# A change to a kernel

A Trainium2 kernel in Tile. Each change is traced through the code before it is run; then its result is given, and at the end why.

## The inputs

From the reference program:

~~~python
D_MODEL = 1024
BATCH = 1
SEQ = 256
DEPTH = 2
N_MIXERS = 2
N_ATTN_LAYERS = (DEPTH + 1) // 2
N_SSM_LAYERS = DEPTH // 2
D_FF = 2816
ATTN_HEADS = 16
ATTN_HEAD_DIM = 64
KV_RANK = 256
IDX_HEADS = 8
IDX_HEAD_DIM = 64
TOPK_MAX = 256
Q_BLOCK = 128
ATTN_Q_DIM = ATTN_HEADS * ATTN_HEAD_DIM
ATTN_IN = ATTN_Q_DIM + KV_RANK + IDX_HEADS * IDX_HEAD_DIM + IDX_HEAD_DIM + IDX_HEADS
SSM_INNER = 2 * D_MODEL
SSM_HEAD_DIM = 64
SSM_HEADS = SSM_INNER // SSM_HEAD_DIM
SSM_GROUPS = 4
SSM_STATE = 128
SSM_CONV = 4
SSM_CHUNK = 128
SSM_CONV_DIM = SSM_INNER + 2 * SSM_GROUPS * SSM_STATE
SSM_IN = SSM_INNER + SSM_CONV_DIM + SSM_HEADS
DEEPNORM_ALPHA = (2.0 * DEPTH) ** 0.25
DEEPNORM_BETA = (8.0 * DEPTH) ** -0.25
LN_EPS = 1e-5
RMS_EPS = 1e-6
kernel_name = 'hybrid_dsa_ssd_macaron_deepnorm'
~~~

The reference program's inputs, by name, type and shape:

~~~text
x: float32 [1, 256, 1024]
ln_g: float32 [2, 3, 1024]
ln_b: float32 [2, 3, 1024]
ffn1_w_in: float32 [2, 1024, 5632]
ffn1_w_out: float32 [2, 2816, 1024]
ffn2_w_in: float32 [2, 1024, 5632]
ffn2_w_out: float32 [2, 2816, 1024]
attn_w_in: float32 [1, 1024, 1864]
attn_kv_norm: float32 [1, 256]
attn_w_uk: float32 [1, 16, 64, 256]
attn_w_uv: float32 [1, 16, 256, 64]
attn_w_out: float32 [1, 1024, 1024]
ssm_w_in: float32 [1, 1024, 5152]
ssm_conv_w: float32 [1, 4, 3072]
ssm_conv_b: float32 [1, 3072]
ssm_dt_bias: float32 [1, 32]
ssm_a_log: float32 [1, 32]
ssm_d: float32 [1, 32]
ssm_norm_g: float32 [1, 2048]
ssm_w_out: float32 [1, 2048, 1024]
~~~

## The kernel

This version passes the check below. Parts that the changes do not touch are left out, as marked.

~~~python
from contextlib import ExitStack
import numpy as np
import concourse.bass as bass
import concourse.tile as tile
from concourse import mybir
from concourse._compat import with_exitstack
from concourse.masks import make_identity
F32 = mybir.dt.float32
F32R = mybir.dt.float32r
AF = mybir.ActivationFunctionType
ALU = mybir.AluOpType
AX = mybir.AxisListType
D = 1024
SEQ = 256
DEPTH = 2
DK = D // 128
FF = 2816
NJ = FF // 128
HEADS = 16
HD = 64
KVR = 256
IH = 8
TOPK = 64
INNER = 2048
SH = 32
SG = 4
ALPHA = (2.0 * DEPTH) ** 0.25
LN_EPS = 1e-5
RMS_EPS = 1e-6
MASKED = -1e30
TAKEN = -3e38
OQ, OC, OQI, OKI, OWI = 0, 1024, 1280, 1792, 1856
OZ, OXS, OB, OCC, ODT = 0, 2048, 4096, 4608, 5120
NA_ATTN = KVR + IH + HD
class Plan:
    def __init__(self):
        self.raws, self.forms = [], []
    def raw(self, a):
        self.raws.append(a)
        return len(self.raws) - 1
    def form(self, r):
        self.forms.append((r, None, False))
        return r
    def append(self, a):
        return self.form(self.raw(a))
    def sum(self, r, other, dma=False):
        self.forms.append((r, other, dma))
WIDE = 2
LAG = 6
FIRST = (8, 12, 16)
SEVEN = (4, 8, 12, 16)
MOST = 2500
def ffn_steps(seven):
    steps, j, o = [], 2 * WIDE, 0
    while j < NJ:
        kind, n = ('S', 4) if j in seven else ('R', 1)
        j += n
        outs = list(range(o, min(o + 4, max(o, j - LAG))))
        o += len(outs)
        steps.append((kind, j - n, outs))
    assert o == NJ - LAG, o
    return steps
def ffn_units(ws, wi, wo, wide, lag, seven, last=True):
    def colblk(c0):
        return wi[:, c0:c0 + 128]
    def ktile(blk):
        n = blk.shape[1]
        return blk.reshape(DK, 128, n).transpose(1, 0, 2)
    def out_unit(j):
        ws.append(wo[j * 128:(j + 1) * 128])
    for w in range(wide):
        j = 2 * w
        blk = np.concatenate([wi[:, j * 128:(j + 2) * 128], wi[:, FF + j * 128:FF + (j + 2) * 128]], axis=1)
        t = ktile(blk)
        for k in range(0, DK, 2):
            ws.append(t[:, k:k + 2].reshape(128, -1))
    def quarter(j, kh):
        blk = np.concatenate([wi[:, j * 128:(j + 2) * 128], wi[:, FF + j * 128:FF + (j + 2) * 128]], axis=1)
        t = ktile(blk)
        return [t[:, k:k + 2].reshape(128, -1) for k in (4 * kh, 4 * kh + 2)]
    for kind, j, outs in ffn_steps(seven):
        if kind == 'S':
            few = len(outs) < 4
            outs = [None] * (4 - len(outs)) + outs
            def out():
                o = outs.pop(0)
                if o is not None:
                    out_unit(o)
            b11 = [ws.append(a) for a in quarter(j, 0)]
            b12 = [ws.raw(a) for a in quarter(j + 2, 0)]
            for i in range(2):
                ws.sum(b11[i], b12[i])
            out()
            b22 = [ws.raw(a) for a in quarter(j + 2, 1)]
            if not few:
                for r in b22:
                    ws.form(r)
            for i in range(2):
                ws.sum(b11[i], b22[i])
            if few:
                for r in b22:
                    ws.form(r)
            out()
            for i in range(2):
                ws.sum(b12[i], b22[i], True)
            b21 = [ws.append(a) for a in quarter(j, 1)]
            out()
            for i in range(2):
                ws.sum(b11[i], b21[i], j < seven[-1] or last)
            out()
        else:
            ws.append(ktile(colblk(j * 128)).reshape(128, -1))
            ws.append(ktile(colblk(FF + j * 128)).reshape(128, -1))
            for o in outs:
                out_unit(o)
    for j in range(NJ - lag, NJ):
        out_unit(j)
def a_units(ws, blk, per):
    t = blk.reshape(DK, 128, -1).transpose(1, 0, 2)
    for k in range(0, DK, per):
        n = min(per, DK - k)
        ws.append(t[:, k:k + n].reshape(128, -1))
def b_units(ws, wi, c0, n):
    for c in range(c0, c0 + n * 128, 128):
        ws.append(wi[:, c:c + 128].reshape(DK, 128, 128).transpose(1, 0, 2).reshape(128, -1))
def attn_units(ws, wi, uk, uv, wo):
    blk = np.concatenate([wi[:, OC:OC + KVR], wi[:, OWI:OWI + IH], wi[:, OKI:OKI + HD]], axis=1)
    a_units(ws, blk, 3)
    a_units(ws, wi[:, OQI:OQI + 512], 2)
    b_units(ws, wi, OQ, 4)
    ukt = uk.transpose(2, 0, 1).reshape(KVR, HEADS * HD)
# ... lines 132 to 139 left out
    def zcol(g):
        return wi[:, OZ + g * 512:OZ + (g + 1) * 512]
    def out(g, k0, k1):
        for k in range(4 * g + k0, 4 * g + k1):
            ws.append(wo[k * 128:(k + 1) * 128])
    def xs(g, i0, i1):
        b_units(ws, wi, OXS + g * 512 + i0 * 128, i1 - i0)
# ... lines 147 to 160 left out
WARM = 3
FILL = 2
def all_units(v):
    ws = Plan()
    ffn_units(ws, v['ffn1_w_in'][0], v['ffn1_w_out'][0], WIDE, LAG, FIRST)
    attn_units(ws, v['attn_w_in'][0], v['attn_w_uk'][0], v['attn_w_uv'][0], v['attn_w_out'][0])
    ffn_units(ws, v['ffn2_w_in'][0], v['ffn2_w_out'][0], WIDE, LAG, SEVEN, False)
    ffn_units(ws, v['ffn1_w_in'][1], v['ffn1_w_out'][1], WIDE, LAG, SEVEN, False)
    ssd_units(ws, v['ssm_w_in'][0], v['ssm_w_out'][0])
    ffn_units(ws, v['ffn2_w_in'][1], v['ffn2_w_out'][1], WIDE, LAG, SEVEN, False)
    return ws
class Weights:
    def __init__(self, nc, raw_tile, split_pool, src, widths, forms, slots, raws):
        self.nc, self.raw_tile, self.sp, self.src = nc, raw_tile, split_pool, src
        self.widths, self.forms, self.slots, self.raws = widths, forms, slots, raws
# ... lines 176 to 194 left out
    def parts(self, u):
        w = self.widths[self.forms[u][0]]
        return [(0, w // 2), (w // 2, w // 2)] if u == 0 else [(0, w)]
    def load(self):
        r = self.loaded
        w = self.widths[r]
        t = self.raw_tile("raw")
        for c, n in self.parts(0) if r == 0 else [(0, w)]:
            self.nc.sync.dma_start(t[:, c:c + n], bass.AP(tensor=self.src.tensor, offset=self.offs[r] + c,
                                                          ap=[[w, 128], [1, n]]))
        self.raw[r] = t
        self.loaded += 1
    def used(self, r):
        self.uses[r] -= 1
        if not self.uses[r]:
            self.raw.pop(r)
            self.dead += 1
    def owe(self, cols):
        self.debt += cols
    def product(self):
        self.debt = max(self.debt - 2400, 0)
    def add(self, u):
        r, other, _ = self.forms[u]
        self.nc.gpsimd.dma_start(self.raw[r], self.raw[other], accum_op=ALU.add)
        self.used(other)
        self.added.add(u)
        self.adds.remove(u)
    def early(self):
        for u in self.adds[:8]:
            r, other, _ = self.forms[u]
            form, use = self.prior[u]
            if max(r, other) < self.loaded and max(form, -1) < self.made and form not in self.late \
                    and (use is None or use < self.summed):
                self.add(u)
    def sum(self):
        u = self.summed
        r, other, dma = self.forms[u]
        while self.loaded <= max(r, other or 0):
            self.load()
        if other is not None and u not in self.added:
            held = [i for i, v in enumerate(self.late) if self.forms[v][0] == r]
            if held:
# ... lines 237 to 244 left out
    def sums(self, ahead=2):
        self.early()
        while self.summed < min(self.n, self.made + ahead):
            u = self.summed
            form = self.prior[u][0]
            if self.forms[u][1] is not None and u not in self.added and (form >= self.made or form in self.late):
                return
            self.sum()
        self.early()
    def make(self, between=None):
# ... lines 255 to 260 left out
        h = self.sp.tile([128, 1024], F32R, name=f"wh{u}", tag="wh", bufs=self.slots)
        lo = self.sp.tile([128, 1024], F32R, name=f"wl{u}", tag="wl", bufs=self.slots)
# ... lines 263 to 282 left out
    def lows(self, keep=0):
        while len(self.late) > max(keep, 0):
            u = self.late.pop(0)
            h, lo = self.hl[u]
            r = self.forms[u][0]
            raw = self.raw[r]
            for c, n in self.parts(u):
                s = slice(c, c + n)
                if u in self.scale:
                    self.nc.vector.scalar_tensor_tensor(lo[:, s], raw[:, s], self.scale[u], h[:, s].bitcast(F32),
# ... lines 293 to 297 left out
    def prefetch(self):
        while self.loaded < self.nraw and self.loaded < self.dead + self.raws:
            self.load()
    def highs(self, n=1):
        while n and self.made < self.n and self.made < self.done + self.slots:
            self.make()
            n -= 1
    def pump(self, n=1, now=False, most=None, sums=True):
        now = now or not self.defer
        if not now:
            self.lows()
        while n and self.made < self.n and self.made < self.done + self.slots:
            if most is not None and self.debt > most and self.made > self.done + 5:
                break
            self.make()
# ... lines 313 to 317 left out
    def get(self, u):
        while self.made <= u:
            assert self.made < self.done + self.slots, (u, self.done)
            self.make()
        if u in self.late:
            self.lows(len(self.late) - 1 - self.late.index(u))
        return self.hl[u]
    def retire(self, upto):
        for u in [u for u in self.hl if u < upto]:
            self.free(u)
    def free(self, u):
        self.hl.pop(u)
        self.done += 1
def head_banks(n, per, base=0):
    return [[base + b + p + 2 * i for i in range(per)] for b in range(0, n, 2 * per) for p in range(2)]
def bcast_rows(ap, off, n):
    return bass.AP(tensor=ap.tensor, offset=ap.offset + off, ap=[[0, 128], [1, n]])
@with_exitstack
def trunk_kernel(ctx: ExitStack, tc: tile.TileContext, widths, forms, x, ln_g, ln_b, wts, kvg, convp,
                 dt_bias, a_log, d_skip, norm_g, out):
    nc = tc.nc
    SLOTS, RAWS = 10, 4
    consts = ctx.enter_context(tc.tile_pool(name="consts", bufs=1))
    ring = ctx.enter_context(tc.tile_pool(name="ring", bufs=1))
    wk = ctx.enter_context(tc.tile_pool(name="wk", bufs=1))
    dram = ctx.enter_context(tc.tile_pool(name="dram", bufs=1, space=bass.MemoryType.DRAM))
    psum = ctx.enter_context(tc.tile_pool(name="psum", bufs=1, space=bass.MemoryType.PSUM))
    ctx.enter_context(tc.manual_schedule())
    cnt = [0]
    def nm(s):
        cnt[0] += 1
        return f"{s}_{cnt[0]}"
    def f4(s):
        return wk.tile([128, 1024], F32, name=nm(s), tag="f4", bufs=12)
    def f2(s):
        return wk.tile([128, 512], F32, name=nm(s), tag="f2", bufs=9)
    def f1(s):
        return wk.tile([128, 256], F32, name=nm(s), tag="f1", bufs=6)
    def r2(s):
        return wk.tile([128, 512], F32R, name=nm(s), tag="r2", bufs=10)
    def tiny(s, n=32):
        return wk.tile([128, n], F32, name=nm(s), tag=f"tiny{n}", bufs=14 if n == 32 else 4)
    def consts_w(s):
        return wk.tile([128, 64], F32, name=nm(s), tag="sp" + s, bufs=1)
    def pmm():
        return psum.tile([128, 512], F32, name=nm("pmm"), tag="pmm", bufs=2)
    spare = [0]
    def pspare(n):
        spare[0] = (spare[0] + 1) % (n + 2)
        if spare[0] < 2:
            return pmm()
        a, b = divmod(spare[0] - 2, 2)
        return psum.tile([128, 512], F32, name=nm("psp"), tag=f"acc{a}{b}", bufs=1)
    def ptr():
        return psum.tile([128, 512], F32, name=nm("ptr"), tag="ptr", bufs=2)
    W = Weights(nc, f4, ring, wts, widths, forms, SLOTS, RAWS)
    xs_ = [consts.tile([128, D], F32, name=f"x{t}") for t in range(2)]
    def load_x(eng, t, hf):
        c = slice(hf * 512, (hf + 1) * 512)
        eng.dma_start(xs_[t][:, c], x[0, t * 128:(t + 1) * 128, c])
    for t in range(2):
        load_x(nc.scalar, t, 0)
    for _ in range(2):
# ... lines 381 to 383 left out
    for _ in range(2):
        W.load()
    half = consts.tile([128, 1], F32, name="half")
    nc.vector.memset(half, 0.5)
    nc.scalar.activation(half, half, AF.Silu)
    ident = consts.tile([128, 128], F32, name="ident")
    make_identity(nc, ident)
    warm = ptr()
    def warm_up(n):
        for i in range(n):
            nc.tensor.transpose(warm[:, (i % 4) * 128:(i % 4 + 1) * 128], ident, ident)
    warm_up(10)
    tri = consts.tile([128, 128], F32, name="tri")
# ... lines 397 to 399 left out
    after = consts.tile([128, 128], F32, name="after")
    nc.gpsimd.memset(after, 1.0)
    nc.gpsimd.affine_select(after, after, pattern=[[-1, 128]], compare_op=ALU.is_gt, fill=0.0,
                            base=0, channel_multiplier=1)
    cbias = consts.tile([128, 128], F32, name="cbias")
# ... lines 405 to 407 left out
    mhalf = consts.tile([128, 1], F32, name="mhalf")
    nc.gpsimd.memset(mhalf, -0.5)
    kvg_sb = consts.tile([128, 2], F32, name="kvg_sb")
    nc.gpsimd.dma_start(kvg_sb, kvg)
    convp_sb = consts.tile([128, 5, 24], F32, name="convp_sb")
    nc.gpsimd.dma_start(convp_sb, convp)
    dtb = consts.tile([128, SH], F32, name="dtb")
    nc.gpsimd.dma_start(dtb, bcast_rows(dt_bias, 0, SH))
    al = consts.tile([128, SH], F32, name="al")
    nc.gpsimd.dma_start(al, bcast_rows(a_log, 0, SH))
    ng_sb = consts.tile([128, 16], F32, name="ng_sb")
    nc.gpsimd.dma_start(ng_sb, norm_g)
    dsk = consts.tile([128, SH], F32, name="dsk")
    nc.gpsimd.dma_start(dsk, bcast_rows(d_skip, 0, SH))
    def rsqrt_pool(src):
        n = src.shape[1]
        o = tiny("rs")
        nc.gpsimd.tensor_tensor(o[:, :n], src, mhalf.to_broadcast([128, n]) if n > 1 else mhalf, op=ALU.pow)
        return o[:, :n]
    def split_psum(H, L, ps):
        nc.scalar.copy(H, ps)
        nc.vector.tensor_sub(L, ps, H.bitcast(F32))
    def mm3(ps, lh, ll, rh, rl, first, last, on=False):
        nc.tensor.matmul(ps, lh, rh, start=first, stop=False, skip_group_check=on)
        nc.tensor.matmul(ps, lh, rl, start=False, stop=False, skip_group_check=on)
        nc.tensor.matmul(ps, ll, rh, start=False, stop=last, skip_group_check=on)
    class XT:
        def __init__(self, ff=False):
            self.ff, self.ps, self.forms = ff, {}, {}
            self.HL = wk.tile([128, DK, 2 * SEQ], F32R, name=nm("xT"), tag="xT", bufs=1)
            self.H, self.L = self.HL[:, :, :SEQ], self.HL[:, :, SEQ:]
        def fill(self, t, hfs=(0, 1)):
            for hf in hfs:
                if self.ff:
                    ps = self.ps[t, hf] = psum.tile([128, 512], F32, name=nm("pxT"), tag=f"acc{t}{hf}", bufs=1)
                else:
                    ps = ptr()
                for i in range(4):
                    k = 4 * hf + i
                    nc.tensor.transpose(ps[:, i * 128:(i + 1) * 128], xs_[t][:, k * 128:(k + 1) * 128], ident)
                sl = (slice(None), slice(4 * hf, 4 * hf + 4), slice(t * 128, (t + 1) * 128))
                split_psum(self.H[sl], self.L[sl], ps.rearrange("p (k t) -> p k t", k=4))
        def sums(self, i):
# ... lines 451 to 453 left out
            def high(name, o):
                self.forms[name] = [wk.tile([128, 512], F32R, name=nm("xf"), tag="f2", bufs=9) for _ in range(2)]
                nc.scalar.copy(self.forms[name][0], o)
            def low(name, o):
                nc.vector.tensor_sub(self.forms[name][1], o, self.forms[name][0].bitcast(F32))
# ... lines 459 to 479 left out
        def side(self, name):
            if name in self.forms:
                H, L = self.forms[name]
                return lambda k: (H[:, k * 128:(k + 1) * 128], L[:, k * 128:(k + 1) * 128])
            t, c = int(name[1]) - 1, int(name[2]) - 1
            sl = slice(t * 128, (t + 1) * 128)
            return lambda k: (self.H[:, 4 * c + k, sl], self.L[:, 4 * c + k, sl])
    def load_ln(i):
        g, b = f4("lng"), f4("lnb")
        nc.gpsimd.dma_start(g, bcast_rows(ln_g, i * D, D))
        nc.gpsimd.dma_start(b, bcast_rows(ln_b, i * D, D))
        return g, b
    def layernorm(t, acc, c, gb, store=False, rest=None, mid=None, pre=None):
# ... lines 493 to 495 left out
        def add(c0, c1, a):
            nc.vector.scalar_tensor_tensor(x_[:, c0:c1], a, c / ALPHA, x_[:, c0:c1], op0=ALU.mult, op1=ALU.add)
        w = D // 2 if rest is None else D // 4
        n = D // w
        for i in range(n):
            if i * w % 512 == 0:
                add(i * w, i * w + 512, acc[i * w // 512])
            if rest is not None and i == n - 1:
                add(i * w, D, rest)
            if pre and i == n - 1:
                pre()
            nc.vector.bn_stats(st[:, i * 6:i * 6 + 6], x_[:, i * w:(i + 1) * w])
# ... lines 508 to 511 left out
        if mid:
            mid()
        hs = [slice(0, 512), slice(512, D)]
        def center(sl):
            nc.vector.scalar_tensor_tensor(x_[:, sl], x_[:, sl], mv[:, 0:1], g[:, sl],
                                           op0=ALU.subtract, op1=ALU.mult)
        def scale(sl):
            nc.vector.scalar_tensor_tensor(x_[:, sl], x_[:, sl], rstd, b[:, sl], op0=ALU.mult, op1=ALU.add)
            if store:
                nc.sync.dma_start(out[0, t * 128:(t + 1) * 128, sl], x_[:, sl])
        if store:
            for sl in hs:
                center(sl)
            for sl in hs if rest is None else [hs[0], slice(512, 768), slice(768, D)]:
                scale(sl)
        else:
            for sl in hs:
                center(sl)
                scale(sl)
    def accs(only=None):
        return {t: [psum.tile([128, 512], F32, name=nm("acc"), tag=f"acc{t}{h}", bufs=1) for h in range(2)]
                for t in range(2) if only in (None, t)}
    def proj_a(ps, xT, t, u0, n, per, retire, k0=0, k1=DK):
        for k in range(k0, k1):
            H, L = W.get(u0 + k // per)
            c = (k % per) * n
            sl = slice(t * 128, (t + 1) * 128)
            mm3(ps, xT.H[:, k, sl], xT.L[:, k, sl], H[:, c:c + n], L[:, c:c + n], k == 0, k == DK - 1)
            if retire and (k % per == per - 1 or k == DK - 1):
                W.retire(u0 + k // per + 1)
    def proj_b(ps, xT, u, retire=True):
        H, L = W.get(u)
        for k in range(DK):
            c = slice(k * 128, (k + 1) * 128)
            mm3(ps, H[:, c], L[:, c], xT.H[:, k, :], xT.L[:, k, :], k == 0, k == DK - 1)
        if retire:
            W.retire(u + 1)
    def proj_w(ps, xT, u):
        H, L = W.get(u)
        for k in range(DK):
            nc.tensor.matmul(ps, H[:, k * 128:(k + 1) * 128], xT.HL[:, k, :], start=k == 0, stop=False)
        for k in range(DK):
            nc.tensor.matmul(ps[:, :SEQ], L[:, k * 128:(k + 1) * 128], xT.H[:, k, :], start=False, stop=k == DK - 1)
        W.retire(u + 1)
    def out_k(acc, t, lh, ll, u, first, last):
        H, L = W.get(u)
        for hf in range(2):
            c = slice(hf * 512, (hf + 1) * 512)
            mm3(acc[t][hf], lh, ll, H[:, c], L[:, c], first, last)
    def tail(acc, c, gb, ks, u, lhs, first, last, hook=None, early=0, ff=False):
        n = len(ks)
        nxt = None
        m = 0 if last else n - 3
        order = [[(i, hf) for hf in range(2) for i in range(n)],
                 [(i, hf) for i in range(m) for hf in range(2)] + [(i, hf) for hf in range(2) for i in range(m, n)]]
        W.highs(8)
        W.lows()
        for t in range(2):
            for s, (i, hf) in enumerate(order[t]):
                if s == n and not t and hook:
                    hook()
                if s == n + FILL and t and not last:
                    nxt = XT(ff)
                    nxt.fill(0)
                H, L = W.get(u + i)
                if t and hf and last:
                    continue
                cs = slice(hf * 512, (hf + 1) * 512)
                mm3(acc[t][hf], *lhs(ks[i], t), H[:, cs], L[:, cs], first and i == 0, i == n - 1)
                if t and hf:
                    W.free(u + i)
                    if s < 2 * n - 2:
                        W.highs()
                        if s < n + FILL - early:
                            W.lows()
            rest = None
            if t and last:
                rest = pmm()[:, :256]
                for q, ps in enumerate((acc[t][1][:, :256], rest)):
                    ws = slice(512 + q * 256, 768 + q * 256)
                    for i, k in enumerate(ks):
                        H, L = W.get(u + i)
                        mm3(ps, *lhs(k, t), H[:, ws], L[:, ws], q == 1 and i == 0, i == n - 1)
            if t:
                W.lows(len(W.late) - 2)
            layernorm(t, acc[t], c, gb, last, rest, (lambda: W.lows(len(W.late) - 1)) if t and not last else None)
            if not t:
                W.highs(8)
                W.lows()
        return nxt
    def ffn(xT, u0, ln_i, first=False, last=False, ff=False, seven_at=SEVEN):
        W.raws = 7
        W.defer = False
        W.debt = 0
        u = u0
        hH, hL = {}, {}
        for w in range(WIDE):
            hH[w], hL[w] = r2("hH"), r2("hL")
        queue = []
        def later(f, d=1):
            while len(queue) < d:
                queue.append([])
            queue[d - 1].append(f)
        def items():
            for f in queue.pop(0) if queue else []:
                f()
        after = []
        def step(n=2, sums=True):
            items()
            W.pump(n, most=MOST, sums=sums)
            while after:
                after.pop(0)()
        ready = {}
        def tr(w):
            pt = psum.tile([128, 512], F32, name=nm("pht"), tag=f"acc1{w}", bufs=1) if w < WIDE else ptr()
            for t in range(2):
                h = ready.pop((t, w))
                for i in range(2):
                    nc.tensor.transpose(pt[:, i * 256 + t * 128:i * 256 + (t + 1) * 128], h[:, i * 128:(i + 1) * 128],
                                        ident)
            nc.scalar.copy(hH[w], pt)
            return lambda: nc.vector.tensor_sub(hL[w], pt, hH[w].bitcast(F32))
        def glu(t, w, c, sil=None):
            g, h = (c[:, :256], c[:, 256:]) if sil is None else (sil, f1("h"))
            nc.scalar.activation(g, c[:, :256], AF.Silu)
            def mul():
                nc.vector.tensor_mul(h, c[:, 256:], g)
                W.owe(800)
                ready[t, w] = h
                if (1 - t, w) in ready:
                    if w >= WIDE and w % 2 == 0:
                        later(lambda: later(lambda f=tr(w): after.append(f)), 2)
                    else:
                        later(lambda: later(tr(w)), 5 - 2 * w if w < WIDE and not first else 2)
            later(mul)
        def wide(t, w, ps, k0, k1):
            proj_a(ps, xT, t, u + 4 * w, 512, 2, t == 1, k0, k1)
        if first:
            W.make(between=lambda: xT.fill(0, [0]))
            warm_up(WARM)
            xT.fill(1, [0])
            for w in range(WIDE):
                ps = [ptr(), ptr()] if w else [pmm(), pmm()]
                for k in range(0, DK, 2):
                    for t in range(2):
                        if (w, k, t) == (0, 0, 1):
                            W.pump(1, now=True)
                        if (w, k) == (0, 2):
                            xT.fill(t, [1])
                            W.pump(1 + 2 * t, now=True)
                        if (w, k, t) == (0, 4, 1):
                            W.pump(3, now=True)
                        wide(t, w, ps[t], k, k + 2)
                    if w:
                        items()
                        W.pump(1, now=True)
                for t in range(2):
                    glu(t, w, ps[t], f1("sil"))
                if not w:
                    for i in range(8):
                        later(lambda i=i: xT.sums(i), 1 + i)
        else:
            for t in range(2):
                for w in range(WIDE):
                    ps = pmm()
                    if t:
                        for k in range(0, DK, 2):
                            wide(t, w, ps, k, k + 2)
                            if k % 4:
                                W.product()
                            if k + 2 < DK:
                                step(1)
                            W.defer = True
                    else:
                        wide(t, w, ps, 0, 5)
                        items()
                        if w == WIDE - 1:
                            W.lows()
                            xT.fill(1)
                            for i in range(8):
                                later(lambda i=i: xT.sums(i), 1 + i // 2)
                        wide(t, w, ps, 5, DK)
                        items()
                    glu(t, w, ps, f1("sil"))
                    if t:
                        step(1)
        W.defer = True
        u += 4 * WIDE
        acc = {}
        def lhs(j, t):
            s = slice((j % 2) * 256 + t * 128, (j % 2) * 256 + (t + 1) * 128)
            return hH[j // 2][:, s], hL[j // 2][:, s]
        def out_pieces(jjs):
            nonlocal u
            for jj in jjs:
                if not acc:
                    acc.update(accs())
                for t in range(2):
                    out_k(acc, t, *lhs(jj, t), u, jj == 0, False)
                W.product()
                u += 1
                W.retire(u)
                step()
        def product(ps, name, first):
            nonlocal u
            side = xT.side(name)
            for k in range(4):
                H, L = W.get(u + k // 2)
                c = slice((k % 2) * 512, (k % 2 + 1) * 512)
                mm3(ps, *side(k), H[:, c], L[:, c], first and not k, k == 3, not first)
            u += 2
            W.product()
            W.retire(u)
        def one(j):
            nonlocal u
            bank = pmm if j % 2 == 0 else ptr
            if j % 2 == 0:
                hH[j // 2], hL[j // 2] = r2("hH"), r2("hL")
            H, L = [a[j // 2][:, (j % 2) * 256:(j % 2 + 1) * 256] for a in (hH, hL)]
            g, h = f1("gate"), f1("h")
            def half(o):
                nonlocal u
                ps = bank()
                proj_w(ps, xT, u)
                W.product()
                u += 1
                nc.scalar.copy(o, ps[:, SEQ:])
                return lambda: nc.vector.tensor_add(o, ps[:, :SEQ], o)
            def mul():
                nc.vector.tensor_mul(h, h, g)
                W.owe(1400)
                later(lambda: nc.scalar.copy(H, h))
                later(lambda: nc.vector.tensor_sub(L, h, H.bitcast(F32)), 2)
            later(half(g))
            step()
            later(lambda: nc.scalar.activation(g, g, AF.Silu))
            later(half(h))
            later(mul, 2)
            step()
        def seven(j, outs):
            few = len(outs) < 4
            outs = [None] * (4 - len(outs)) + outs
            def out():
                o = outs.pop(0)
                if o is not None:
                    out_pieces([o])
            w = j // 2
            for i in (w, w + 1):
                hH[i], hL[i] = r2("hH"), r2("hL")
            X, Y, Z = pmm(), ptr() if few else pmm(), None
            c1, c2 = f4("c1"), f4("c2")
            p1, u2, u3, y5 = c1[:, :512], c1[:, 512:], c2[:, :512], c2[:, 512:]
            def c12():
                nc.vector.tensor_sub(u2, Y, u2)
                W.owe(600)
                later(lambda: glu(0, w + 1, u2))
            def c22():
                nc.vector.tensor_sub(y5, y5, u3)
                W.owe(600)
                later(lambda: glu(1, w + 1, y5))
            def c11():
                nc.vector.tensor_add(p1, Z, p1)
                W.owe(600)
                later(lambda: glu(0, w, p1))
            product(X, "A11", True)
            product(Y, "Q1", True)
            nc.scalar.copy(p1, X)
            nc.scalar.copy(y5, Y)
            step(4)
            out()
            if few:
                product(X, "S2", False)
                nc.scalar.copy(u2, X)
                step()
            product(Y, "Q4", False)
            if few:
                later(c12)
            step()
            if not few:
                product(X, "S2", False)
                nc.scalar.copy(u2, X)
                later(c12)
                step(sums=j < seven_at[-1])
            out()
            product(X, "S3", False)
            nc.scalar.copy(u3, X)
            later(c22)
            step()
            Z = ptr()
            product(Z, "A12", True)
            later(c11)
            step()
            out()
            product(X, "A22", False)
            glu(1, w, X, f1("sil"))
            step()
            out()
        for kind, j, outs in ffn_steps(seven_at):
            W.raws = 9 if j < 18 else 7
            if kind == 'S':
                seven(j, outs)
            else:
                one(j)
                out_pieces(outs)
        while queue:
            items()
        while after:
            after.pop(0)()
        gb = load_ln(ln_i)
        return u + LAG, tail(acc, 0.5, gb, list(range(NJ - LAG, NJ)), u, lhs, False, last, ff=ff)
    def attention(xT, u, ln_i):
        kiT = f1("kiT")
        cT = [r2("cT") for _ in range(2)]
        qiT = f4("qiT")
        lt, ki, qs, ss = {}, {}, {}, {}
        uq = u + 3
        def latent(t):
            ps = pmm()
            proj_a(ps[:, :NA_ATTN], xT, t, u, NA_ATTN, 3, t == 1)
            lt[t] = f2("lt")
            nc.scalar.copy(lt[t][:, :NA_ATTN], ps[:, :NA_ATTN])
            sq = f1("sq")
            ss[t] = tiny("ss")
            nc.scalar.activation(sq, lt[t][:, :KVR], AF.Square, accum_out=ss[t][:, 0:1])
        def latent_norm(t):
            nc.vector.tensor_scalar(ss[t][:, 1:2], ss[t][:, 0:1], 1.0 / KVR, RMS_EPS, op0=ALU.mult, op1=ALU.add)
            rc = rsqrt_pool(ss[t][:, 1:2])
            ki[t] = f1("ki")
            nc.vector.tensor_copy(ki[t][:, :128].rearrange("p (a d) -> p a d", a=2),
                                  lt[t][:, KVR + IH:NA_ATTN][:, None, :].to_broadcast([128, 2, HD]))
            wi = lt[t][:, KVR:KVR + IH]
            nc.vector.tensor_scalar(wi, wi, IH ** -0.5, None, op0=ALU.mult)
            nc.vector.tensor_scalar(lt[t][:, :KVR], lt[t][:, :KVR], rc, None, op0=ALU.mult)
        def qi_wide(t, k0, k1, ps):
            proj_a(ps, xT, t, uq, 512, 2, t == 1, k0, k1)
            if k1 == DK:
                qs[t] = f2("qs")
                nc.scalar.copy(qs[t], ps)
        def latent_tr(t):
            ts_ = slice(t * 128, (t + 1) * 128)
            pt = ptr()
            for i in range(2):
                nc.tensor.transpose(pt[:, i * 128:(i + 1) * 128], lt[t][:, i * 128:(i + 1) * 128], ident)
            nc.tensor.transpose(pt[:, 256:384], ki[t][:, :128], ident)
            cf = f1("cf")
            for i in range(2):
                nc.vector.tensor_scalar(cf[:, i * 128:(i + 1) * 128], pt[:, i * 128:(i + 1) * 128],
                                        kvg_sb[:, i:i + 1], None, op0=ALU.mult)
            nc.vector.tensor_copy(kiT[:, ts_], pt[:, 256:384])
            cv = [c.rearrange("p (r s) -> p r s", r=2)[:, :, ts_] for c in cT]
            cfv = cf.rearrange("p (r s) -> p r s", r=2)
            nc.scalar.copy(cv[0], cfv)
            nc.vector.tensor_sub(cv[1], cfv, cv[0].bitcast(F32))
        def qi_tr(t):
            pt = ptr()
            for i in range(4):
                nc.tensor.transpose(pt[:, i * 128:(i + 1) * 128], qs[t][:, i * 128:(i + 1) * 128], ident)
            nc.scalar.copy(qiT.rearrange("p (k t) -> p k t", k=4)[:, :, t * 128:(t + 1) * 128],
                           pt.rearrange("p (k t) -> p k t", k=4))
        latent(0)
        ps = pmm()
        qi_wide(0, 0, 7, ps)
        xT.fill(1)
        latent_norm(0)
        qi_wide(0, 7, DK, ps)
        latent(1)
        latent_tr(0)
        W.raws = 4
        W.defer = True
        W.pump(3)
        ps = pmm()
        qi_wide(1, 0, 4, ps)
        qi_tr(0)
        latent_norm(1)
        W.pump(2)
        qi_wide(1, 4, DK, ps)
        u = uq + 4
        qT = [f4("qT") for _ in range(2)]
        qv = [q.rearrange("p (k t) -> p k t", k=4) for q in qT]
        mb, score = {}, {}
        def score_pair(t, b):
            nk = 128 * (t + 1)
            per = 512 // nk
            if not b:
                score[t] = f1("sc")
            hss = head_banks(IH, per)[2 * b:2 * b + 2]
            ps = [ptr(), ptr()]
            for i in range(per):
                for q in range(2):
# ... lines 901 to 923 left out
        def topk(t, r0, r1):
            nk = 128 * (t + 1)
            sc = score[t]
            for r in range(r0, r1):
                m8 = tiny("m8")
                nc.vector.max(out=m8[:, :8], in_=sc[:, :nk])
                nc.vector.match_replace(out=sc[:, :nk], in_to_replace=m8[:, :8], in_values=sc[:, :nk],
                                        imm_value=TAKEN)
            if r1 == TOPK // 8:
                m = mb[t] = f1("mb")
                nc.vector.tensor_scalar(m[:, :nk], sc[:, :nk], -2e38, MASKED, op0=ALU.is_gt, op1=ALU.mult)
                nc.vector.tensor_add(m[:, nk - 128:nk], m[:, nk - 128:nk], cbias)
# ... lines 936 to 939 left out
        def q_tile(i):
            ps = pspare(2)
            uu = u + i if i < 4 else u + 4 + i
            proj_b(ps[:, :256], xT, uu, False)
            nc.scalar.copy(qv[i // 4][:, i % 4, :], ps[:, :256])
            W.free(uu)
            W.pump(2 if i < 4 else 1)
        def k_pair(m2):
            ps = pspare(2)
            for i in range(2):
                m = 2 * m2 + i
                for r in range(2):
                    H, L = W.get(uk + r)
                    c = slice(m * 128, (m + 1) * 128)
                    rs = slice(r * 256, (r + 1) * 256)
                    mm3(ps[:, i * 256:(i + 1) * 256], H[:, c], L[:, c], cT[0][:, rs], cT[1][:, rs], r == 0, r == 1)
            nc.scalar.copy(kT[m2 // 2][:, (m2 % 2) * 512:(m2 % 2 + 1) * 512], ps)
        def v_half(t, hf):
            ps = pspare(2)
            c = slice(hf * 512, (hf + 1) * 512)
            for r in range(2):
                H, L = W.get(uv + r)
                s = slice(r * 256 + t * 128, r * 256 + (t + 1) * 128)
                mm3(ps, cT[0][:, s], cT[1][:, s], H[:, c], L[:, c], r == 0, r == 1)
            nc.scalar.copy(v[t][:, c], ps)
# ... lines 965 to 967 left out
        def pair_heads(t, hf, b):
            return head_banks(8, 512 // (128 * (t + 1)), 8 * hf)[2 * b:2 * b + 2]
        def logits(t, hf, b, now=True):
            hss = pair_heads(t, hf, b)
            nk, per = 128 * (t + 1), len(hss[0])
            bank = pmm if t else lambda: pspare(2)
            ps = [bank(), bank()]
            for i in range(per):
                for q in range(2):
# ... lines 977 to 984 left out
            for q in range(2):
                for i, h in enumerate(hss[q]):
                    c = slice(i * nk, (i + 1) * nk)
                    nc.vector.tensor_tensor_reduce(out=lg[q][:, c], in0=ps[q][:, c], in1=mb[t][:, :nk],
                                                   scale=-(HD ** -0.5), scalar=3e38, op0=ALU.add, op1=ALU.min,
# ... lines 990 to 993 left out
        def exps(t, hs, lg, mx):
            nk = 128 * (t + 1)
            for i, h in enumerate(hs):
                c = slice(i * nk, (i + 1) * nk)
                nc.scalar.activation(lg[:, c], lg[:, c], AF.Exp, bias=mx[:, h:h + 1], scale=-1.0,
                                     accum_out=sums[t][:, h:h + 1])
        def normalise(t, hf, b):
            hss = pair_heads(t, hf, b)
            nk = 128 * (t + 1)
            s = slice(hss[0][0], hss[1][-1] + 1)
            nc.vector.reciprocal(rsum[t][:, s], sums[t][:, s])
            for q in range(2):
                for i, h in enumerate(hss[q]):
                    c = slice(i * nk, (i + 1) * nk)
                    nc.vector.tensor_scalar(lgs[t, hf, b][q][:, c], lgs[t, hf, b][q][:, c], rsum[t][:, h:h + 1], None,
                                            op0=ALU.mult)
        def p_tr(t, hf, b):
            pTs[t, hf, b] = []
            for lg in lgs.pop((t, hf, b)):
                pt = ptr()
                for i in range(4):
                    nc.tensor.transpose(pt[:, i * 128:(i + 1) * 128], lg[:, i * 128:(i + 1) * 128], ident)
                pT = f2("pT")
                nc.scalar.copy(pT, pt)
                pTs[t, hf, b].append(pT)
        def pv(t, hf, b):
            hss = pair_heads(t, hf, b)
            if not b:
                po[t, hf] = psum.tile([128, 512], F32, name=nm("po"), tag=f"acc1{hf}", bufs=1)
            pT = pTs.pop((t, hf, b))
            for i in range(len(hss[0])):
                for kt in range(t + 1):
# ... lines 1026 to 1031 left out
        def o_split(t, hf):
            oT[t, hf] = (r2("oH"), r2("oL"))
            split_psum(*oT[t, hf], po[t, hf])
        def lhs(k, t):
            s = slice((k % 4) * 128, (k % 4 + 1) * 128)
            H, L = oT[t, k // 4]
            return H[:, s], L[:, s]
        def out_part(k, hf, t):
            if not acc:
                acc.update(accs(0))
            H, L = W.get(uo + k)
            cs = slice(hf * 512, (hf + 1) * 512)
            mm3(acc[t][hf], *lhs(k, t), H[:, cs], L[:, cs], k == 0, k == 7)
        def out_both(k, t):
            for hf in range(2):
                out_part(k, hf, t)
# ... lines 1048 to 1124 left out
        acc[1] = [psum.tile([128, 512], F32, name=nm("acc"), tag="acc10", bufs=1)]
# ... lines 1126 to 1131 left out
        acc[1].append(psum.tile([128, 512], F32, name=nm("acc"), tag="acc11", bufs=1))
# ... lines 1133 to 1137 left out
        for hf in range(2):
            for k in range(4, 8):
                if hf and k == 4:
                    W.lows(len(W.late) - 1)
                    nxt = XT(True)
# ... lines 1143 to 1151 left out
    def ssd(xT, u, ln_i):
# ... lines 1153 to 1156 left out
        scr = dram.tile([2, SH, 128], F32, name="scr")
# ... lines 1158 to 1160 left out
        def soft_a():
            for t in range(2):
                v = dtr[:, t * 32:(t + 1) * 32]
                p.tensor_add(v, v, dtb)
            p.tensor_scalar(ab, dtr, 0.0, None, op0=ALU.min)
            p.tensor_scalar(dt, dtr, 0.0, None, op0=ALU.max)
            p.tensor_sub(ab, ab, dt)
# ... lines 1168 to 1185 left out
        def cumsums():
            pt = ptr()
            for t in range(2):
                v = adt[:, t * 32:(t + 1) * 32]
                nc.tensor.matmul(pt[:, t * 32:(t + 1) * 32], tri, v, start=True, stop=True)
                nc.tensor.matmul(pt[:32, 128 + t * 128:256 + t * 128], v, tri, start=True, stop=True)
            nc.tensor.matmul(pt[:, 64:96], after, adt[:, :32], start=True, stop=True)
            nc.scalar.activation(dend, pt[:, 64:96], AF.Exp)
            nc.scalar.activation(eacs, pt[:, 32:64], AF.Exp)
# ... lines 1195 to 1208 left out
        def z0(t, c):
            if not t and not c:
                zs[0] = f4("zs")
            ps = pspare(4)
            proj_a(ps[:, :272], xT, t, u + 3 * c, 272, 3, False)
            if t:
                for i in range(3):
                    W.free(u + 3 * c + i)
            if c == 0:
                nc.scalar.copy(dtr[:, t * 32:(t + 1) * 32], ps[:, :32])
                return lambda: nc.scalar.activation(zs[0][:, t * 512:t * 512 + 240], ps[:, 32:272], AF.Silu)
            return lambda: nc.scalar.activation(zs[0][:, t * 512 + 240:t * 512 + 512], ps[:, :272], AF.Silu)
        zps, turn = {}, [2]
        def xbank():
            turn[0] += 1
            return psum.tile([128, 512], F32, name=nm("pxs"), tag=("acc00", "acc01", "acc10")[turn[0] % 3], bufs=1)
        def z_half(g, t, i, uu):
            if not i:
                zps[t] = ptr() if t and g == 1 else pmm()
            ps = zps[t]
            for k in range(4 * i, 4 * i + 4):
                H, L = W.get(uu + k // 2)
                c = slice((k % 2) * 512, (k % 2 + 1) * 512)
                sl = slice(t * 128, (t + 1) * 128)
                mm3(ps, xT.H[:, k, sl], xT.L[:, k, sl], H[:, c], L[:, c], k == 0, k == DK - 1)
                if t and k % 2:
                    W.free(uu + k // 2)
            if i:
# ... lines 1237 to 1240 left out
        def decay_load(t, g):
            M[t, g] = f4("M")
            nc.gpsimd.dma_start(M[t, g], scr[t:t + 1, g * 8:(g + 1) * 8, :].rearrange("o h l -> o (h l)")
                                .to_broadcast([128, 1024]))
        bT, cTt = f4("bT"), f4("cTt")
        late = []
        def flush():
            while late:
                nc.scalar.activation(*late.pop(0), AF.Silu)
        def conv(ps, i, out_t):
            w = convp_sb
            a = f1("cv")
            nc.scalar.activation(a, ps[:, :256], AF.Identity, bias=w[:, 4, i:i + 1], scale=w[:, 3, i:i + 1])
            flush()
            for s in range(1, 4):
                nc.vector.scalar_tensor_tensor(a[:, s:], ps[:, :256 - s], w[:, 3 - s, i:i + 1], a[:, s:],
                                               op0=ALU.mult, op1=ALU.add)
            late.append((out_t, a))
        def bc_tile(i):
            ps = xbank()
            proj_b(ps[:, :256], xT, u + 10 + i, False)
            W.free(u + 10 + i)
            dst = bT if i < 4 else cTt
            conv(ps, 16 + i, dst[:, (i % 4) * 256:(i % 4 + 1) * 256])
            W.pump(1 + i % 2)
        cbm = f4("cbm")
        cbx = f2("cbx")
        def cb_cross():
            pt = pspare(4)
            for g in range(SG):
                nc.tensor.matmul(pt[:, g * 128:(g + 1) * 128], bT[:, g * 256:g * 256 + 128],
                                 cTt[:, g * 256 + 128:g * 256 + 256], start=True, stop=True)
            nc.scalar.copy(cbx, pt)
        def cb(t):
            pt = pspare(4)
            for g in range(SG):
                c = slice(g * 256 + t * 128, g * 256 + (t + 1) * 128)
                nc.tensor.matmul(pt[:, g * 128:(g + 1) * 128], bT[:, c], cTt[:, c], start=True, stop=True)
            nc.vector.tensor_mul(cbm[:, t * 512:(t + 1) * 512].rearrange("p (g l) -> p g l", g=SG),
                                 pt.rearrange("p (g l) -> p g l", g=SG),
                                 tri[:, None, :].to_broadcast([128, SG, 128]))
        acc = {}
        def hv(ap):
            return ap.rearrange("p (h d) -> p h d", h=8)
        def hb(ap, g):
            return ap[:, g * 8:(g + 1) * 8][:, :, None].to_broadcast([128, 8, 64])
        def decay_seg(t, g, on_act=False):
            m = M[t, g]
            for h in range(8):
                hs = slice(h * 128, (h + 1) * 128)
                a = acs[t][:, g * 8 + h:g * 8 + h + 1]
                if on_act:
                    nc.scalar.activation(m[:, hs], m[:, hs], AF.Relu, bias=a, scale=-1.0)
                else:
                    nc.vector.tensor_scalar(m[:, hs], m[:, hs], a, 0.0, op0=ALU.subtract, op1=ALU.min)
        def decay_exp(t, g, on_act=False):
            nc.scalar.activation(M[t, g], M[t, g], AF.Exp, scale=-1.0 if on_act else 1.0)
        def decay_cb(t, g):
            mv = M[t, g].rearrange("p (h l) -> p h l", h=8)
            nc.vector.tensor_mul(mv, mv, cbm[:, None, t * 512 + g * 128:t * 512 + (g + 1) * 128]
                                 .to_broadcast([128, 8, 128]))
        yT = {}
        y, xd, xe, ss = {}, {}, {}, {}
        def x_tok(t, g):
            if t:
                pt = ptr()
            elif g < 3:
                pt = psum.tile([128, 512], F32, name=nm("pxt"), tag="acc11", bufs=1)
            else:
                pt = pmm()
            for i in range(4):
                nc.tensor.transpose(pt[:, i * 128:(i + 1) * 128], xsT[g][i][:, t * 128:(t + 1) * 128], ident)
            y[t], xd[t] = f2("xdt"), f2("xtok")
            nc.vector.tensor_mul(hv(y[t]), hv(pt), hb(dt[:, t * 32:(t + 1) * 32], g))
            nc.vector.tensor_mul(hv(xd[t]), hv(pt), hb(dsk, g))
        def x_end(g):
            xe[g] = f2("xe")
            nc.vector.tensor_mul(hv(xe[g]), hv(y[0]), hb(dend, g))
        def diag(t, g):
            m = M.pop((t, g))
            py = ptr()
            for h in range(8):
                nc.tensor.matmul(py[:, h * 64:(h + 1) * 64], m[:, h * 128:(h + 1) * 128],
                                 y[t][:, h * 64:(h + 1) * 64], start=True, stop=True)
            return py
        def carry(g):
            po = psum.tile([128, 512], F32, name=nm("po"), tag="acc11", bufs=1) if g < 2 else pmm()
            nc.tensor.matmul(po, cbx[:, g * 128:(g + 1) * 128], xe[g], start=True, stop=True)
            nc.vector.tensor_mul(hv(xe[g]), hv(po), hb(eacs, g))
            nc.vector.tensor_add(xd[1], xd[1], xe[g])
        def gate(t, g, py):
            nc.vector.tensor_add(y[t], py, xd[t])
            nc.vector.tensor_mul(y[t], y[t], zs[g][:, t * 512:(t + 1) * 512])
        def square(t):
            ss[t] = tiny("ss")
            nc.scalar.activation(xd[t], y[t], AF.Square, accum_out=ss[t][:, 0:1])
        def root(t):
            nc.vector.tensor_scalar(ss[t][:, 1:2], ss[t][:, 0:1], 1.0 / 512, RMS_EPS, op0=ALU.mult, op1=ALU.add)
            ss[t] = rsqrt_pool(ss[t][:, 1:2])
        def norm(t):
            nc.scalar.activation(y[t], y[t], AF.Copy, scale=ss[t])
        def y_tr(t, g):
            pt = ptr()
            for i in range(4):
                nc.tensor.transpose(pt[:, i * 128:(i + 1) * 128], y[t][:, i * 128:(i + 1) * 128], ident)
            yT[g, t] = (r2("yH"), r2("yL"))
            split_psum(*yT[g, t], pt)
        def xs_tile(g, i, uu):
            if not i:
                xsT[g] = []
            ps = xbank() if g < 3 else pmm()
            proj_b(ps[:, :256], xT, uu, False)
            W.free(uu)
            o = wk.tile([128, 256], F32, name=nm("xsT"), tag="xsT", bufs=5)
            conv(ps, g * 4 + i, o)
            xsT[g].append(o)
            W.pump(1)
        def out_piece(k, uu):
            if not acc:
                acc.update(accs())
            for t in range(2):
                H, L = yT[k // 4, t]
                s = slice(k % 4 * 128, (k % 4 + 1) * 128)
                out_k(acc, t, H[:, s], L[:, s], uu, k == 0, False)
            W.free(uu)
            W.pump(1)
# ... lines 1367 to 1408 left out
        py = {}
# ... lines 1410 to 1463 left out
        def late_y():
            y_tr(1, 3)
        def lhs(k, t):
            H, L = yT[k // 4, t]
            s = slice(k % 4 * 128, (k % 4 + 1) * 128)
            return H[:, s], L[:, s]
        gb = load_ln(ln_i)
        return u + 6, tail(acc, 1.0, gb, list(range(10, 16)), u, lhs, False, False, late_y, ff=True)
    xT = XT(True)
    u, xT = ffn(xT, 0, 0, first=True, seven_at=FIRST)
    u, xT = attention(xT, u, 1)
    u, xT = ffn(xT, u, 2, ff=True)
    u, xT = ffn(xT, u, 3)
    u, xT = ssd(xT, u, 4)
    u, _ = ffn(xT, u, 5, last=True)
    assert u == W.n, (u, W.n)
_ARGS = ['x', 'ln_g', 'ln_b', 'wts', 'kvg', 'convp', 'dt_bias', 'a_log', 'd_skip', 'norm_g']
def kernel(**inputs):
# ... lines 1482 to 1498 left out
    for name in _ARGS:
        a = np.ascontiguousarray(host[name])
        arrays[f"in_{name}_dram"] = a
        args.append(nc.dram_tensor(f"in_{name}_dram", a.shape, _mybir.dt.from_np(a.dtype),
                                   kind="ExternalInput").ap())
    args.append(nc.dram_tensor("out_0_dram", (1, SEQ, D), _mybir.dt.from_np(np.dtype('float32')),
# ... lines 1505 to 1510 left out
~~~

## The check

Each version is built for the chip and then run in the instruction-level simulator with its race detector on. The run must end, and the outputs must be finite and agree with the reference within bounds. A version can fail by a data race, a semaphore race, a deadlock, NaN or inf, wrong values, a read of memory that it has not written, or a refusal by the build. The simulator fills memory that was never written with NaN and refuses most reads of bytes that still belong to an earlier tile. Tile gives a tile its slot at its first write; tiles of one tag take their slots in the order in which the code first writes them, while other ready work may be reordered; a deadlock over slots is found when the kernel is built.

## Change 1, to the kernel above

~~~diff
--- before.py
+++ after.py
@@ -47,7 +47,7 @@
         self.forms.append((r, other, dma))
 WIDE = 2
 LAG = 6
-FIRST = (8, 12, 16)
+FIRST = (5, 9, 13, 17)
 SEVEN = (4, 8, 12, 16)
 MOST = 2500
 def ffn_steps(seven):
@@ -605,8 +605,12 @@
         W.debt = 0
         u = u0
         hH, hL = {}, {}
-        for w in range(WIDE):
-            hH[w], hL[w] = r2("hH"), r2("hL")
+        odd = seven_at[0] % 2
+        def place(j):
+            return divmod(j if j < 2 * WIDE else j + odd, 2)
+        def room(w):
+            if w not in hH:
+                hH[w], hL[w] = r2("hH"), r2("hL")
         queue = []
         def later(f, d=1):
             while len(queue) < d:
@@ -623,6 +627,7 @@
                 after.pop(0)()
         ready = {}
         def tr(w):
+            room(w)
             pt = psum.tile([128, 512], F32, name=nm("pht"), tag=f"acc1{w}", bufs=1) if w < WIDE else ptr()
             for t in range(2):
                 h = ready.pop((t, w))
@@ -639,7 +644,7 @@
                 W.owe(800)
                 ready[t, w] = h
                 if (1 - t, w) in ready:
-                    if w >= WIDE and w % 2 == 0:
+                    if w >= WIDE and (w - place(seven_at[0])[0]) % 2 == 0:
                         later(lambda: later(lambda f=tr(w): after.append(f)), 2)
                     else:
                         later(lambda: later(tr(w)), 5 - 2 * w if w < WIDE and not first else 2)
@@ -699,8 +704,9 @@
         u += 4 * WIDE
         acc = {}
         def lhs(j, t):
-            s = slice((j % 2) * 256 + t * 128, (j % 2) * 256 + (t + 1) * 128)
-            return hH[j // 2][:, s], hL[j // 2][:, s]
+            w, i = place(j)
+            s = slice(i * 256 + t * 128, i * 256 + (t + 1) * 128)
+            return hH[w][:, s], hL[w][:, s]
         def out_pieces(jjs):
             nonlocal u
             for jj in jjs:
@@ -724,10 +730,10 @@
             W.retire(u)
         def one(j):
             nonlocal u
-            bank = pmm if j % 2 == 0 else ptr
-            if j % 2 == 0:
-                hH[j // 2], hL[j // 2] = r2("hH"), r2("hL")
-            H, L = [a[j // 2][:, (j % 2) * 256:(j % 2 + 1) * 256] for a in (hH, hL)]
+            bank = pmm if j % 2 == 0 or odd else ptr
+            w, i = place(j)
+            room(w)
+            H, L = [a[w][:, i * 256:(i + 1) * 256] for a in (hH, hL)]
             g, h = f1("gate"), f1("h")
             def half(o):
                 nonlocal u
@@ -755,9 +761,7 @@
                 o = outs.pop(0)
                 if o is not None:
                     out_pieces([o])
-            w = j // 2
-            for i in (w, w + 1):
-                hH[i], hL[i] = r2("hH"), r2("hL")
+            w, _ = place(j)
             X, Y, Z = pmm(), ptr() if few else pmm(), None
             c1, c2 = f4("c1"), f4("c2")
             p1, u2, u3, y5 = c1[:, :512], c1[:, 512:], c2[:, :512], c2[:, 512:]
@@ -813,10 +817,10 @@
             else:
                 one(j)
                 out_pieces(outs)
-        while queue:
+        while queue or after:
+            while after:
+                after.pop(0)()
             items()
-        while after:
-            after.pop(0)()
         gb = load_ln(ln_i)
         return u + LAG, tail(acc, 0.5, gb, list(range(NJ - LAG, NJ)), u, lhs, False, last, ff=ff)
     def attention(xT, u, ln_i):
~~~

### Trace

1. The diff, in order.
   - `FIRST` becomes (5, 9, 13, 17): the step list and packed weight order of the first FFN.
   - The up-front `r2` pairs go. `odd`, `place(j)` and `room(w)` arrive, which touch the keys of `hH`/`hL` and tag `r2` (10 slots).
   - `tr` calls `room(w)`.
   - The parity test in `glu` is taken relative to `place(seven_at[0])[0]`.
   - `lhs` indexes through `place`.
   - `one` uses `pmm` for both halves when `odd`, and `place`/`room` for its pair.
   - `seven` takes `w` from `place` and allocates no pairs.
   - The final drain alternates `after` and `items()`.

2. `ffn_steps((5,9,13,17))` by hand, starting at j=4.
   - 4 is R, outs `range(0, min(4, max(0,-1)))` = none.
   - 5 is S, j becomes 9, outs 0,1,2 and o=3.
   - 9 is S, j=13, outs 3..6, o=7. 13 is S, outs 7..10, o=11. 17 is S, j=21, outs 11..14, o=15.
   - 21 is R, j=22, outs [15], o=16. The assert wants 22-6=16 and holds.
   
   `ffn_units` and `ffn` read the same list, and both pad outs to [None,0,1,2] with `few` true for j=5. The last S block reads columns up to (17+4)*128 = 2688, inside 2816. Unit order in the `few` case is A11, Q1, S2, Q4, out, S3, A12, out, A22, out on both sides.

3. Does `place` cover each column block once? With odd=1: 0..3 give pairs 0 and 1; 4 gives (2,1); 5 gives (3,0); 8 gives (4,1); 9 gives (5,0); 17 gives (9,0); 20 gives (10,1); 21 gives (11,0). `seven(j)` produces `w` and `w+1`, so j=5 fills pairs 3 and 4, matching 5..8. The left half of pair 2 and the right half of pair 11 are never written, but no j maps there and `lhs` slices 128 columns of one half. With SEVEN, odd=0 and `place` is the old `divmod(j, 2)`.

4. Are pairs written before `lhs` asks for them? Counting `items()` calls in the first FFN: the w=1 loop takes 1..4, and tr(0) runs at 3 with its subtraction at 4. `one(4)` takes 5 and 6; the w=1 `mul` runs at 5, so tr(1) runs at 7. `seven(5)` begins with two products, then `step(4)` is 7, the S2 step is 8 and the Q4 step is 9. hL[1] is written at 8; `one(4)`'s H at 8 and L at 9. The first real out, j=0, is emitted after 9, and j=2 later. All of those keys exist by then.

5. Are the activation sums ready? They are queued at 1+i, so sums(0..3) run at 1..4, 4 and 5 inside `one(4)`, 6 at the first step of `seven(5)` and 7 at the S2 step. Formerly four R steps came first and all eight were finished. `side("Q1")` with the name absent would index past the end of the string, so order matters. Q1 is asked for after sums(5), S2 after sums(6), Q4 and S3 after sums(7). Which call makes which form lies in lines 451-453 and 459-479, left out. The printed lines show six calls ahead of Q1 and seven ahead of S2; no failure can be read off, though this remains open.

6. Does any `acc` bank become overwritten too early? The first XT has `ff`, so `fill` leaves x-transposes in all four acc banks for `sums`. tr(0) and tr(1) take acc10 and acc11 at items 3 and 7, the same places in the queue as before the change, because one R step still supplies items 5 and 6. `accs()` is first written at out 0, after items 9, when sums(7) and the subtraction for pair 1 have been emitted.

7. Parity in `glu`. For j=5, pair 4 finishes first (`mul(1,4)` at 13, tr(4) at 15), then pair 3 (`mul` at 14, tr at 16, subtraction through `after` at 17). With base 3, w=3 gives 0, the deferred branch, and w=4 the other; the old test gave the first pair of each S block this branch too. `seven(9)` has outs 3,4,5,6; out 5 needs pair 3 and comes well past 17. Its outs 3 and 4 read pairs 1 and 2. The relation repeats for 13 and 17.

8. Slots of `r2`. First-write order by pairs is 0,1,2,4,3,6,5,8,7,10,9,11. Five pairs fill the ten slots. Pair 6 is first written at the last out of `seven(9)`, by which point outs 0..3 have released pairs 0 and 1. Pairs 8 and 7 come at the end of `seven(13)` and beyond, when pairs 2, 3 and 4 (outs 4..8) are read. Pair 10 comes at the last out of `seven(17)`, after out 13; pairs 5 and 6 (outs 9..12) are past. Pair 11 finds 6 and 7 spent. Four live pairs, 8..11, enter the tail. No circular wait appears.

9. PSUM rotation. `one(4)`'s two `pmm` tiles reuse the w=0 banks, last read at item 1. In `seven(5)`, X reuses the bank of half(g), read at 5; Y and Z reuse the w=1 `ptr` banks, read at 5. tr(4) and tr(3) follow c12 (9) and c11 (12). `one(21)` in `pmm` takes Y of `seven(17)`, then X, whose `mul` ran two items earlier. Its `ptr` neighbour tr(9) keeps its bank to itself.

10. The drain. Number the items of `seven(17)` s1..s10: tr(10) at s10; in `one(21)` tr(9) at s11, its subtraction after s12; out 15 runs s13, with `mul`. Copy and subtraction for (11,0) fall at s14 and s15 inside the loop. `items()` with an empty queue does nothing, and the loop repeats if `after` grows. Everything `tail` reads for 16..21 is emitted.

11. Pools `f1` and `f4`. `f1`: sil a,b, h a,b, sil c,d fill six; g reuses sil a, freed at item 1, and the next three reuse sil b and the pair-0 h tiles, freed by 3. `f4` carries raws (9 allowed) and c1/c2 in each S block; the loading lines in `make`, `sum` and `__init__` are partly left out.

12. Weighing: indices, pairs, banks and slot order all close. The riskiest new access is `product(Y, "Q1", True)` so soon after the sums, closed only partly by the count in `later(lambda i=i: xT.sums(i), 1 + i)`: six calls precede it. The forecast is a pass, with a build refusal as the remaining danger.

Verdict before the run: it passes the check (chance of passing: 77 in 100).

### Result

The version passed the check. It also gave the right result on a Trainium2 chip.

## Why change 1 passed

A near version deadlocked:

~~~text
DeadlockException: Deadlock detected!
Tile ptr_171_1573 (needed by I-1574, InstMatmult from kernel.py::635) is waiting for a slot of tag 'ptr' of pool 'psum' (bufs=2); all of that tag's slots are held by ptr_161_1534, ptr_168_1553.
Tile lnb_175_1632 (needed by I-1634, InstDMACopy from kernel.py::490) is waiting for a slot of tag 'f4' of pool 'wk' (bufs=12); all of that tag's slots are held by c1_137_1272, lng_174_1631, raw_149_1415, raw_150_1436, raw_152_1461, raw_153_1463, raw_154_1487, raw_155_1489, raw_158_1512, raw_162_1542, raw_163_1544, raw_173_1624.
If the tiles on a line above must be live at the same time, raise bufs= for their tag or give some of them another tag.
[cut]
~~~

From that version to this one:

~~~diff
--- before.py
+++ after.py
@@ -731,5 +731,5 @@
         def one(j):
             nonlocal u
-            bank = pmm if j % 2 == 0 else ptr
+            bank = pmm if j % 2 == 0 or odd else ptr
             w, i = place(j)
             room(w)
~~~

The tightest place is the `ptr` bank pair at the end of `seven(17)` in the first FFN. `tr(10)` takes one bank at s10, and its subtraction is queued for s11. `one(21)` then emits `half(g)` before s11. At s11 the queue runs `tr(9)` first, since it was queued at s9, then the subtraction for pair 10, then the `tensor_add` for g.

`bank = pmm if j % 2 == 0 or odd else ptr` keeps `half(g)` out of `ptr`, so `tr(9)` finds the bank that Z left, last read by `c11` at s7. In `pmm`, X was last read at s9.

Without `or odd`, j=21 picks `ptr`. The message shows it: `ptr_161_1534` and `ptr_168_1553` hold both slots and `ptr_171_1573` waits at the transpose in `tr`. Counting `nm` calls gives 161 to `tr(10)`, 168 to `half(g)` and 171 to `tr(9)`. The reads that would free the two come later in program order than `tr(9)`.

The rule: a tag's `bufs` tiles cannot all be held when another needs a slot, if the reads that free them come after it in program order and cannot run before it. The `lnb` line hangs on the same wait: `c1_137_1272` is the `c1` of `seven(17)`, and the `h` that `glu(0, w, p1)` left in its first half is read by `tr(9)`. Before change 1, the last S block of FIRST began at 16 and covered 16 to 19, so `one(20)` followed it and took `pmm`.

The trace in hindsight. Step 9 decided it: `one(21)` in `pmm` leaves "its `ptr` neighbour tr(9)" a bank. Step 10 gives the timing behind it, tr(10) at s10 and tr(9) at s11. The trace did not ask what happens with both halves in `ptr`, and step 12 named Q1 as the riskiest access instead of this place.

The pass settles the doubt of step 5, which rested on the left-out lines of `sums`: the forms exist when `product` asks for them. It also settles the `f4` doubt of step 11, which rested on left-out loading lines. The chip run was right too.

To carry over. When a changed step order puts a block's first PSUM tile ahead of a queued transpose in the same tag, list, in program order, each tile's first write and last read, and check that a slot is free at each first write.
